# A change to a kernel

A Trainium2 kernel in raw Bass. Each change is traced through the code before it is run; then its result is given, and at the end why.

## The inputs

From the reference program:

~~~python
D_MODEL = 1024
BATCH = 1
SEQ = 512
DEPTH = 1
D_CONV = D_MODEL
CONV_WIDTH = 3
HEAD_DIM = 64
N_HEADS = D_MODEL // HEAD_DIM
N_KV_HEADS = N_HEADS // 8
GROUP = N_HEADS // N_KV_HEADS
WINDOW = 128
BLOCK = 128
N_BUCKETS = 32
MAX_DISTANCE = 128
D_FF = 4 * D_MODEL
EPS = 1e-6
NEG_INF = -1e30
Q_COLS = N_HEADS * HEAD_DIM
KV_COLS = N_KV_HEADS * HEAD_DIM
IN_COLS = 3 * D_CONV + Q_COLS + 2 * KV_COLS + 2 * D_MODEL
SPLITS = (D_CONV, 2 * D_CONV, 3 * D_CONV,
          3 * D_CONV + Q_COLS,
          3 * D_CONV + Q_COLS + KV_COLS,
          3 * D_CONV + Q_COLS + 2 * KV_COLS,
          3 * D_CONV + Q_COLS + 2 * KV_COLS + D_MODEL)
kernel_name = "hybrid_conv_swa_gated_block"
_drawn_inputs = setup_inputs
def setup_inputs(seed: int = 0) -> dict:
    key = jax.random.key(seed)
    ks = jax.random.split(key, 14)
    f32 = jnp.float32
    nrm = lambda k, shape, scale: jax.random.normal(k, shape, f32) * scale
    return {
        "x": nrm(ks[0], (BATCH, SEQ, D_MODEL), 1.0),
        "attn_norm_g": 1.0 + nrm(ks[1], (DEPTH, D_MODEL), 0.05),
        "w_in": nrm(ks[2], (DEPTH, D_MODEL, IN_COLS), D_MODEL ** -0.5),
        "conv_w": nrm(ks[3], (DEPTH, CONV_WIDTH, D_CONV), CONV_WIDTH ** -0.5),
        "w_conv_out": nrm(ks[4], (DEPTH, D_CONV, D_MODEL), D_CONV ** -0.5),
        "attn_sinks": nrm(ks[5], (DEPTH, N_HEADS), 0.5),
        "rel_bias": nrm(ks[6], (N_BUCKETS, N_HEADS), 0.5),
        "w_attn_out": nrm(ks[7], (DEPTH, Q_COLS, D_MODEL), Q_COLS ** -0.5),
        "w_o": nrm(ks[8], (DEPTH, D_MODEL, D_MODEL), D_MODEL ** -0.5),
        "mlp_norm_g": 1.0 + nrm(ks[9], (DEPTH, D_MODEL), 0.05),
        "w_up": nrm(ks[10], (DEPTH, D_MODEL, D_FF), D_MODEL ** -0.5),
        "w_down": nrm(ks[11], (DEPTH, D_FF, D_MODEL), D_FF ** -0.5),
        "final_norm_g": 1.0 + nrm(ks[12], (D_MODEL,), 0.05),
    }
def setup_inputs(seed=0):
    import zlib
    import numpy as np
    out = dict(_drawn_inputs(seed))
    spreads = {}
    factors = {'attn_sinks': 8.0}
    for name, (base, spread) in spreads.items():
        noise = np.random.default_rng([zlib.crc32(name.encode()), seed]).standard_normal(out[name].shape)
        drawn = base * np.exp(spread * noise) if base else spread * noise
        out[name] = __import__('jax').numpy.asarray(drawn.astype(out[name].dtype))
    for name, factor in factors.items():
        out[name] = (out[name] * factor).astype(out[name].dtype)
    return out
~~~

## The kernel

This version passes the check below. Parts that the changes do not touch are left out, as marked.

~~~python
from contextlib import ExitStack
import numpy as np
import concourse.bass as bass
from concourse import mybir
F32 = mybir.dt.float32
F32R = mybir.dt.float32r
ALU = mybir.AluOpType
ACT = mybir.ActivationFunctionType
P = 128
D = 1024
T = 512
KT = D // P
TB = T // P
# ... lines 14 to 27 left out
STAGES = 12
# ... lines 29 to 98 left out
def build(nc, x, attn_norm_g, w_in, conv_w, w_conv_out, attn_sinks, rel_bias, w_attn_out, w_o,
          mlp_norm_g, w_up, w_down, final_norm_g, out):
    ctx = ExitStack()
    with ctx:
# ... lines 103 to 115 left out
        h = place("h", [P, 2, KT, T], F32R)
        qa_at = top[0]
        qa = place("qa", [P, KT, T])
        y = place("y", [P, KT, T])
        ao = place("ao", [P, 4, T], offset=qa_at + 4 * KT * T)
        one_at = top[0]
        bias = place("bias", [P, HEADS, 2 * P])
        qs = place("qs", [P, KT, 2, P], F32R)
# ... lines 124 to 126 left out
        mixed = place("mixed", [P, KT, T], offset=one_at)
        hid = place("hid", [P, KT, T], offset=one_at)
        res = place("res", [P, TB, D], offset=one_at + 4 * KT * T)
        top[0] = max(top[0], one_at + 4 * 2 * KT * T)
# ... lines 131 to 136 left out
        slot_at = [two_at + 2 * KT * T * i for i in range(3)]
        s_hi_tile = [place(f"s_hi_tile{i}", [P, 4, 2 * P], F32R, offset=o) for i, o in enumerate(slot_at)]
        s_lo_tile = [place(f"s_lo_tile{i}", [P, 4, 2 * P], F32R, offset=o + 2 * 4 * 4 * P) for i, o in enumerate(slot_at)]
        top[0] = max(top[0], two_at + 4 * 2 * KT * T)
        raw += [place(f"raw{i}", [P, 1024], offset=two_at + 6 * KT * T + 4 * 1024 * (i - 4)) for i in range(4, 6)]
# ... lines 142 to 150 left out
        b2_sum, b1_sum = (place(n, [P, 4, 2 * P], offset=two_at + 6 * KT * T + o) for n, o in
                          (("b2_sum", 0), ("b1_sum", KT * T)))
# ... lines 153 to 176 left out
        pcol = place("pcol", [P, 5 * KT])
        rbt = place("rbt", [HEADS, BUCKETS])
        rrow_at = top[0]
        prow = place("prow", [5 * KT, P])
# ... lines 181 to 196 left out
        g1, g2 = 0, KT
        bias_rows = nc.dram_tensor("bias_rows", (HEADS, 3 * P), F32)
        h_sums = nc.dram_tensor("h_sums", (4, 2, P, 8 * P), F32)
        pair = [ctx.enter_context(nc.psum_tensor(f"pair{i}", [P, 2, T], F32)) for i in range(4)]
        bank = [pair[i // 2][:, i % 2, :] for i in range(8)]
# ... lines 202 to 204 left out
        B_SC, B_PT, B_PV, B_VT = 2, 4, 6, 7
# ... lines 206 to 217 left out
        par_t, par_ready = sem("par_t"), sem("par_ready")
        sq_done, rms_step, xn_ready, xt_ready = sem("sq_done"), sem("rms_step"), sem("xn_ready"), sem("xt_ready")
# ... lines 220 to 242 left out
        squared, s_sum, s_hi, s_lo = sem("squared"), sem("s_sum"), sem("s_hi"), sem("s_lo")
        prod, drained, gfin_in = sem("prod"), sem("drained"), sem("gfin_in")
        passed = sem("passed")
        root_done, root3_part, root3_done = sem("root_done"), sem("root3_part"), sem("root3_done")
        ss3_ready, fin_step = sem("ss3_ready"), sem("fin_step")
        gained, gained_late = sem("gained"), sem("gained_late")
        out_early, out_late = [sem(f"out_early{b}") for b in range(TB)], sem("out_late")
        def wait(eng, s, value):
            if not isinstance(value, int) or value > 0:
                eng.wait_ge(s, value)
        def wait_apart(eng, s, value):
            wait(eng, s, value)
            if not isinstance(value, int):
                eng.sem_inc(passed, 1)
        def f32(ap):
            return ap.bitcast(F32)
        def cols(start, size):
            return bass.ds(start, size)
        def wait_used(eng, s, i):
            eng.wait_ge(prod, 14 * s + 2 * i + 2)
        def wait_strip(eng, s):
            eng.wait_ge(half_ready[1], s + 1)
        def weights(s, kh, nh):
            if s < 4:
                w, row, col = (w_conv_out, w_attn_out, w_in, w_o)[s], 0, COL_GA if s == 2 else 0
            elif is_up(s):
                w, row, col = w_up, 0, D * (s // 2 - 2)
            else:
                w, row, col = w_down, KT * (s // 2 - 2), 0
            return w.rearrange("(k p) n -> p k n", p=P)[:, cols(row + 4 * kh, 4), col + 512 * nh:col + 512 * nh + 512]
        def home_rows(home):
            return home_raw[home][:, :].rearrange("p (k n) -> p k n", k=4)
        HS = (M7, M6, M5, M3)
        def corner(i, j):
            return res[:, 2 * i:2 * i + 2, 512 * j:512 * j + 512]
        def four_of(t, i, j):
            return t[:, 4 * j:4 * j + 4, 2 * P * i:2 * P * i + 2 * P]
        def a_part(s, i, j):
            return four_of({0: y, 1: qa, 3: mixed}.get(s, hid), i, j)
        def sum_of(s, which):
            return {2: b2_sum, 1: b1_sum}[which] if s < 2 else {2: m2_sum, 1: m1_sum}[which]
        def part_source(s, i):
            return {M1: a_part(s, 0, 0), N2: a_part(s, 0, 1), M6: sum_of(s, 2), M5: sum_of(s, 1),
                    M7: a_part(s, 1, 0), M3: a_part(s, 0, 1), N4: a_part(s, 1, 1)}[i]
        def ao_corner(i, j):
            return four_of(mixed, i, 1) if j else four_of(ao, i, 0)
        def gate_part(i):
            if i == M6:
                return g_hi, g_lo
            if i in HS:
                slot = {M5: 2, M3: 0, M7: 1}[i]
                return s_hi_tile[slot], s_lo_tile[slot]
            a, b = {M1: (0, 0), N2: (0, 1), N4: (1, 1)}[i]
            return [four_of(h[:, part, :, :], a, b) for part in range(2)]
        def four(r):
            return pair[r][:, :, :].rearrange("p a (b n) -> p (a b) n", b=2)
        def early(b):
            return 0 if b < 2 else 1
        block = ctx.enter_context(nc.Block())
        @block.sync
        def _(sp):
            def load_chunk(c, step, it, src):
                its = [it] if isinstance(it, int) else range(it.first, it.end)
                backs = [raw_back(c + step * i) for i in its]
                n = raw_slot(c + step * first_of(it))
                assert all(raw_slot(c + step * i) == n for i in its)
                if backs[0] is not None:
                    wait_apart(sp, lo_ready, at(lambda v: v - min(backs) + 1, c, step, it))
                dst = raw[n][:, :].rearrange("p (k n) -> p k n", k=src.shape[1])
                sp.dma_start(dst, src).then_inc(raw_in[n], 16)
            def load_t(s, step, it, w, col):
                v = w.rearrange("(k p) n -> p k n", p=P)
                for a in range(2):
                    load_chunk(2 * s + a, 2 * step, it, v[:, 4 * a:4 * a + 4, cols(col, SC)])
            for b in range(TB):
                sp.dma_start(xn[:, b, :], x[b * P:(b + 1) * P, :]).then_inc(x_in[b], 16)
            load_t(S_KV, 0, 0, w_in, COL_KV)
            load_t(S_Q, 0, 0, w_in, COL_Q)
            for i in range(1, 3):
                load_t(S_Q + i, 0, 0, w_in, COL_Q + SC * i)
# ... lines 323 to 329 stand in the diff
            with sp.Fori(0, 4) as n:
                it = Pass(n, 0, 4)
                load_t(S_MIX, 3, it, w_in, n * SC + COL_C)
                load_t(S_MIX + 1, 3, it, w_in, n * SC + COL_X)
                load_t(S_MIX + 2, 3, it, w_in, n * SC + COL_B)
            def load_block(s, kh, nh):
                name = f"B{kh + 1}{nh + 1}"
                done = {"B11": b11_in, "B22": b22_in, "B12": b12_in, "B21": b21_in}[name]
                sp.dma_start(home_rows(home_of(s, name)), weights(s, kh, nh)).then_inc(done, 16)
            def load_conv_gate(n):
                load_t(S_OUT + n, 0, 0, w_in, n * SC + COL_GC)
            def load_sum(k):
                for part, t in enumerate(gate_part(HS[k])):
                    sp.dma_start(f32(t[:, :, :]), h_sums[k, part, :, :].rearrange("p (k n) -> p k n", k=4)
                                 ).then_inc(hs_in[k], 16)
            def load_residual(i):
                sp.dma_start(res[:, 2 * i:2 * i + 2, :], x[2 * P * i:2 * P * i + 2 * P, :].rearrange(
                    "(b p) n -> p b n", p=P)).then_inc(res_in[i], 16)
            def load_blocks(s):
                wait_used(sp, s - 1, M1)
                load_block(s, 0, 0)
                wait_used(sp, s - 1, N2)
                load_block(s, 0, 1)
                wait_used(sp, s - 1, M5)
                load_block(s, 1, 0)
                wait_used(sp, s - 1, M3)
                load_block(s, 1, 1)
            load_conv_gate(0)
            load_conv_gate(1)
            wait_strip(sp, S_OUT - 1)
            load_block(0, 0, 1)
            load_block(0, 0, 0)
            load_block(0, 1, 0)
            wait_strip(sp, S_OUT + 1)
            load_block(0, 1, 1)
            sp.wait_ge(hs_out, 16 * 8)
            load_sum(1)
            load_blocks(1)
            load_blocks(2)
            load_sum(2)
            load_sum(3)
            sp.wait_ge(s_sum, 8)
            load_conv_gate(2)
            wait_used(sp, 1, N4)
            load_sum(0)
            sp.wait_ge(t3_in, 16 * 3)
            load_block(3, 0, 1)
            wait_used(sp, 2, M6)
            load_block(3, 0, 0)
            load_block(3, 1, 0)
            load_conv_gate(3)
            wait_used(sp, 2, M5)
            load_residual(0)
            wait_used(sp, 2, M7)
            load_residual(1)
            wait_strip(sp, S_OUT + 3)
            load_block(3, 1, 1)
            for s in range(4, STAGES):
                load_blocks(s)
            sp.wait_ge(squared, 4 * ((STAGES - 4) // 2 - 1) + 2)
            sp.dma_start(gfin[:, :], bass.AP(final_norm_g.tensor, 0, [[0, P], [1, D]])).then_inc(gfin_in, 16)
            def store(eng, b, ch):
                eng.dma_start(out[b * P:(b + 1) * P, 512 * ch:512 * ch + 512],
                              res[:, b, 512 * ch:512 * ch + 512]).then_inc(out_done, 16)
            for b, late in ((0, 1), (0, 0), (1, 1), (1, 0), (2, 1), (2, 0), (3, 1)):
                if late:
                    sp.wait_ge(out_late, b + 1)
                    store(sp, b, 1 - early(b))
                else:
                    sp.wait_ge(out_early[b], 1)
                    store(sp, b, early(b))
            sp.wait_ge(out_done, 16 * 2 * TB)
        @block.gpsimd
        def _(pool):
            g = nc.gpsimd
            g.memset(ident[:, :], 0.0).then_inc(ident_step, 1)
            g.memset(eps[:, :], EPS).then_inc(ident_step, 1)
            pool.wait_ge(ident_step, 2)
            g.affine_select(out=ident[:, :], in_=ident[:, :], compare_op=ALU.not_equal, fill=1.0, base=0,
                            pattern=[[-1, P]], channel_multiplier=1).then_inc(ident_step, 1)
# ... lines 410 to 441 left out
                r = res[:, b, 512 * ch:512 * ch + 512]
                g.tensor_tensor(r, r, gfin[:, 512 * ch:512 * ch + 512], ALU.mult).then_inc(gained, 1)
            pool.wait_ge(gfin_in, 16)
            gain(0)
            gain(1)
        N_ZEROED = 3
        @block.tensor
        def _(pe):
            mm = nc.tensor.matmul
            def transposed_strip(s, step, it, t, tstep, rhs, hooks={}, k_wait=None,
                                 bank_wait=None, by_chunk=False, swapped=False):
                first = first_of(it)
                w = wgt[weight_slot(s + step * first)][:, :, :].rearrange("p c (k n) -> p c k n", k=KT)
                quarters = [(j, e) for j in range(2) for e in range(2)]
                if by_chunk:
                    quarters = [(j, e) for e, j in quarters]
                for q, (j, e) in enumerate(quarters):
                    if e == 0 and t + tstep * first > 0:
                        who = FREES[KINDS[t - 1 + tstep * first]][j]
                        wait(pe, (free_act if who == "A" else free_dve)[j],
                             at(lambda v: frees(who, j, v), t - 1, tstep, it))
                    if e == 0 and bank_wait:
                        bank_wait(j)
                    if j == 0:
                        wait(pe, lo_ready, at(lambda v: 2 * v + e + 1, s, step, it))
                    for k in range(4 * e, 4 * e + 4):
                        if j == 0 and k_wait:
                            k_wait(k)
                        half = cols((1 - j if swapped else j) * P, P)
                        wh, wl = w[:, 0, k, half], w[:, 1, k, half]
                        mm(bank[j][:, :], wh, rhs[:, 0, k, :], start=(k == 0), stop=False)
                        mm(bank[j][:, :], wh, rhs[:, 1, k, :], start=False, stop=False)
                        last = mm(bank[j][:, :], wl, rhs[:, 0, k, :], start=False, stop=(k == KT - 1))
                    if e == 1:
                        last.then_inc(half_ready[j], 1)
                    for f in hooks.get(q, ()):
                        f()
            def scores(n, qd):
                if qd == 0:
                    pe.wait_ge(free_dve[1], 1)
                    wait(pe, qs_ready, 2 * n + 2)
                wait(pe, logits, 4 * n + qd)
                kbs, lo = keys_of(n)
                keys = cols((n + kbs[0] - 1) * P, len(kbs) * P)
                for i in range(4):
                    head = 4 * qd + i
                    acc = bank[B_SC + i // 2][:, 256 * (i % 2) + lo:256 * (i % 2) + 256]
                    q = qs[:, head // 2, head % 2, :]
                    kg = head // (HEADS // KV)
                    mm(acc, q, khi[:, kg, keys], start=True, stop=False)
                    last = mm(acc, q, klo[:, kg, keys], start=False, stop=True)
                last.then_inc(qk_ready, 1)
            def transpose_probs(n, qd):
                wait(pe, p_ready, 4 * n + (qd + 1))
                wait(pe, pt_ready, 8 * n + 2 * qd)
                kbs, _ = keys_of(n)
                for kb in kbs:
                    for i in range(4):
                        c = 2 * (i % 2) + i // 2
                        last = nc.tensor.transpose(bank[B_PT + kb][:, c * P:(c + 1) * P],
                                                   pr[:, qd % 2, i, kb * P:(kb + 1) * P], ident[:, :])
                    last.then_inc(t_ready, 2 // len(kbs))
            def values(n, qd):
                wait(pe, pt_ready, 8 * n + (2 * qd + 2))
                if qd == 0:
                    wait(pe, vs_ready, n + 1)
                wait(pe, pv_out, 4 * n + qd)
                kg = qd // 2
                steps = [(kb, part) for kb in keys_of(n)[0] for part in range(2)]
                for e, (kb, part) in enumerate(steps):
                    last = mm(bank[B_PV][:, :], vs[:, kb, kg, :, :].rearrange("p a d -> p (a d)"), pt[:, part, kb, :],
                              start=(e == 0), stop=(e == len(steps) - 1))
                last.then_inc(pv_ready, 1)
            def x_transpose(b, k):
                return nc.tensor.transpose(bank[k][:, b * P:(b + 1) * P], xn[:, b, k * P:(k + 1) * P], ident[:, :])
            def idle_transposes(n):
                for _ in range(n):
                    nc.tensor.transpose(bank[KT - 2][:, 3 * P:T], ident[:, :], ident[:, :])
            pe.wait_ge(ident_step, 3)
            idle_transposes(28)
# ... lines 522 to 532 stand in the diff
                if b < TB - 1:
                    idle_transposes(4)
            def first_tile(k):
                pe.wait_ge(h_ready, k + 1)
            transposed_strip(S_KV, 0, 0, 0, 0, h, k_wait=first_tile, by_chunk=True, swapped=True)
            def value_transposes():
                pe.wait_ge(free_act[0], 1)
                for b in range(TB):
                    last = nc.tensor.transpose(bank[B_VT][:, b * P:(b + 1) * P], ty[:, 1, b * P:(b + 1) * P],
                                               ident[:, :])
                last.then_inc(vt_done, 1)
            with pe.Fori(0, 2) as i:
                it = Pass(i, 0, 2)
                transposed_strip(S_Q, 2, it, 1, 2, h)
                transposed_strip(S_Q + 1, 2, it, 2, 2, h)
            value_transposes()
            def mixer_block(n, it, before):
                def on(f, m, qd):
                    return lambda: f(m, qd)
                prev = before is not None
                transposed_strip(S_MIX, 3, it, 5, 3, h, hooks={
                    1: [on(values, before, 2)] if prev else [],
                    2: [on(scores, n, 0)] + ([on(transpose_probs, before, 3)] if prev else [])})
                transposed_strip(S_MIX + 1, 3, it, 6, 3, h, hooks={
                    0: ([on(values, before, 3)] if prev else []) + [on(scores, n, 1)],
                    2: [on(transpose_probs, n, 0)],
                    3: [on(scores, n, 2)]})
                transposed_strip(S_MIX + 2, 3, it, 7, 3, h, hooks={
                    0: [on(values, n, 0)],
                    1: [on(transpose_probs, n, 1)],
                    2: [on(scores, n, 3)],
                    3: [on(values, n, 1), on(transpose_probs, n, 2)]})
            mixer_block(0, 0, None)
            with pe.Fori(1, TB) as n:
                mixer_block(n, Pass(n, 1, TB), n - 1)
            def conv_gate_strips(first):
                for n in (first, first + 1):
                    hooks = {1: [lambda: values(3, 2), lambda: transpose_probs(3, 3)], 3: [lambda: values(3, 3)]}
                    transposed_strip(S_OUT + n, 0, 0, 17 + n, 0, h, hooks=hooks if n == 0 else {})
            conv_gate_strips(0)
            def residual_transposes(i, j, r):
                for k in range(4):
                    for b in range(2):
                        last = nc.tensor.transpose(four(r)[:, k, b * P:(b + 1) * P],
                                                   res[:, 2 * i + b, 512 * j + k * P:512 * j + (k + 1) * P], ident[:, :])
                last.then_inc(rt_ready, 1)
            def row_transposes():
                pe.wait_ge(rbc_ready, 1)
                pe.wait_ge(h2_raw, 12)
                for b in range(TB):
                    last = nc.tensor.transpose(bank[7][:, b * P:(b + 1) * P], rbc[:, b, :], ident[:, :])
                last.then_inc(rrow_t, 1)
            def weight_parts(s, i):
                n = unit(s, i)
                thi = high[n % 2][:, :].rearrange("p (k n) -> p k n", k=4)
                tlo = home_lo[home_of(s, MOVING[i])][:, :].rearrange("p (k n) -> p k n", k=4)
                return n, thi, tlo
            def up_product(s, i, fresh, between=None):
                n, whi, wlo = weight_parts(s, i)
                acc = four(region(s, i))
                if s < 2:
                    ahi, alo = s_hi_tile[slot_of(s, i)], s_lo_tile[slot_of(s, i)]
                elif s == 2:
                    ahi, alo = gate_part(i)
                else:
                    ahi, alo = h2_hi[i], h2_lo[i]
                for kind in range(3):
                    if kind == 0:
                        pe.wait_ge(m_hi, n + 1)
                        if s < 2:
                            pe.wait_ge(s_hi, part_no(s, i) + 1)
                        elif s == 2 and i in HS:
                            pe.wait_ge(hs_in[HS.index(i)], 32)
                        elif s == 4:
                            pe.wait_ge(h2_split, i + 1)
                    elif kind == 1:
                        if s < 2:
                            pe.wait_ge(s_lo, part_no(s, i) + 1)
                        elif s == 4:
                            pe.wait_ge(h2_ready, i + 1)
# ... lines 613 to 615 left out
                    for f in range(4):
                        for k in range(4):
                            last = mm(acc[:, f, :], w[:, k, f * P:(f + 1) * P], a_[:, k, :],
                                      start=(fresh and kind == 0 and k == 0 and f % 2 == 0),
                                      stop=(kind == 2 and k == 3), skip_group_check=True)
                        if kind == 2 and f % 2 == 1:
                            last.then_inc(prod, 1)
                    if between and kind == between[0]:
                        between[1]()
            def product(s, i, fresh, between=None):
# ... lines 626 to 631 left out
                for at_, (b, kind) in enumerate(order):
# ... lines 633 to 641 left out
                    for k in range(4):
                        last = mm(pair[region(s, i)][:, b, :], a_[:, k, b * P:(b + 1) * P], w[:, k, :],
                                  start=(fresh and kind == 0 and k == 0), stop=(kind == 2 and k == 3),
                                  skip_group_check=True)
                    if kind == 2:
                        last.then_inc(prod, 1)
# ... lines 648 to 692 left out
            pe.wait_ge(copied, 9)
            up_product(2, M3, False)
            pe.wait_ge(summed, 8)
            up_product(2, N4, False)
            conv_gate_strips(2)
            for s in range(3, STAGES):
                if is_up(s):
                    g = up_no(s)
                    if s == 4:
                        pe.wait_ge(h2_raw, 8)
                    else:
                        pe.wait_ge(relu_done, 4 * ((s - 4) // 2))
                    up_product(s, M1, True, between=(1, corner_21) if s == 4 else None)
                    pe.wait_ge(drained, drained_before(s + 1))
                    up_product(s, N2, True)
                    pe.wait_ge(copied, 3 * g + 1)
                    up_product(s, M6, False)
                    if s == 4:
                        pe.wait_ge(h2_raw, 16)
                    up_product(s, M5, True, between=(0, row_transposes) if s == 4 else None)
                    pe.wait_ge(copied, 3 * g + 2)
                    up_product(s, M7, False)
                    pe.wait_ge(copied, 3 * g + 3)
                    up_product(s, M3, False)
                    pe.wait_ge(summed, 3 * g + 2)
                    up_product(s, N4, False)
                    continue
                base_ = drained_before(s)
                more = 1 if alone(s) else 0
                pe.wait_ge(summed, 3 * up_no(s - 1) + 1)
                product(s, M1, True)
                if s == 3:
                    pe.wait_ge(ao_copied, 1)
                if s == 5:
                    pe.wait_ge(rrow_ready, 1)
                product(s, N2, s < 6)
                pe.wait_ge(drained, base_ + 1)
                product(s, M6, False)
                if s == 3:
                    pe.wait_ge(mix_hi, 4)
                    pe.wait_ge(drained, 2)
                    residual_transposes(0, 0, 0)
                pe.wait_ge(summed, 3 * up_no(s - 1) + 3)
                product(s, M5, True)
                pe.wait_ge(drained, base_ + 2 + more)
                product(s, M7, False)
                pe.wait_ge(drained, base_ + 3 + more)
                product(s, M3, False)
                pe.wait_ge(drained, base_ + 4 + more)
                if s == 3:
                    pe.wait_ge(h2_raw, 4)
                    residual_transposes(1, 1, 0)
                product(s, N4, False, between=(2, corner_12) if s == 3 else None)
        @block.scalar
        def _(act):
            a = nc.scalar.activation
            def slot_free(s, step, it):
                s1 = s + step * first_of(it)
                if s1 < 0:
                    return
                wait(act, half_ready[1], at(lambda v: v + 1, s, step, it))
            def hi_chunks(s, step=0, it=0, chunks=(0, 1)):
                s1 = s + step * first_of(it)
                for e in chunks:
                    c, c1 = 2 * s + e, 2 * s1 + e
                    wait(act, raw_in[raw_slot(c1)], at(lambda v: 16 * raw_uses(v), c, 2 * step, it))
                    if e == 0:
                        slot_free(s - 2, step, it)
                    a(wgt[weight_slot(s1)][:, 0, 1024 * e:1024 * e + 1024], raw[raw_slot(c1)][:, :],
                      ACT.Copy).then_inc(hi_ready, 1)
            act.dma_start(prow[0:KT, :], attn_norm_g.rearrange("a (k p) -> (a k) p", p=P)).then_inc(rows_in, 16)
            act.dma_start(prow[KT:2 * KT, :], mlp_norm_g.rearrange("a (k p) -> (a k) p", p=P)).then_inc(rows_in, 16)
            act.dma_start(prow[2 * KT:5 * KT, :], conv_w.rearrange("a t (k p) -> (a t k) p", p=P)).then_inc(rows_in, 16)
            act.wait_ge(ident_step, 2)
            a(rms[:, 0, 0:1], eps[:, :], ACT.Sqrt)
            for b in range(TB):
                act.wait_ge(x_in[b], 16)
                a(ta[:, :, :].rearrange("p a n -> p (a n)"), xn[:, b, :], ACT.Square,
                  accum_out=ssq[:, b:b + 1]).then_inc(sq_done, 1)
                act.wait_ge(sq_done, b + 1)
# ... lines 773 to 782 stand in the diff
            a(ty[:, 1, :], bank[0][:, :], ACT.Copy).then_inc(free_act[0], 1)
            act.wait_ge(half_ready[1], 1)
            for kg in range(KV):
                for up in range(2):
                    a(khi[HD * up:HD * up + HD, kg, :], bank[1][HD * kg:HD * kg + HD, :], ACT.Copy,
                      scale=SCALE).then_inc(k_hi, 1)
            def sum_high(k):
                act.wait_ge(hs_step, (3, 5, 7, 9)[k])
                a(hs_hi[k][:, :, :], hs_sum[k][:, :, :], ACT.Copy).then_inc(hs_split, 1)
            for m in range(4):
                hi_chunks(S_Q + 1 + m)
                if m:
                    sum_high(m - 1)
                act.wait_ge(half_ready[0], 2 + m)
                a(qa[:, 2 * m, :], bank[0][:, :], ACT.Copy).then_inc(free_act[0], 1)
            sum_high(3)
            def stage_queries(n):
                wait(act, qk_ready, 4 * n)
                act.wait_ge(free_dve[1], frees("D", 1, S_MIX - 1))
                act.wait_ge(free_act[0], frees("A", 0, S_MIX - 1))
                for par in range(2):
                    half = slice(HD * par, HD * par + HD)
                    a(qs[half, :, par, ::-1], qa[half, :, cols(n * P, P)], ACT.Copy).then_inc(qs_hi, 1)
            def stage_values(n):
                if isinstance(n, int):
                    act.wait_ge(v_ready, 1)
                wait(act, pv_ready, 4 * n)
                kbs, _ = keys_of(n)
                blocks = cols(n + kbs[0] - 1, len(kbs))
                a(vs[:, kbs[0]:2, :, 0, :], vnat[:, blocks, :].rearrange("p b (g d) -> p b g d", g=KV),
                  ACT.Copy).then_inc(vs_hi, 1)
            def exponentials(n, qd):
                wait(act, shift_ready, 4 * n + (qd + 1))
                _, lo = keys_of(n)
                for i in range(4):
                    v = pr[:, qd % 2, i, lo:2 * P]
                    a(v, v, ACT.Exp, bias=neg_m[:, qd % 2, i:i + 1], accum_out=den[:, qd % 2, i:i + 1])
                a(snk_d[:, qd % 2, :], snk_d[:, qd % 2, :], ACT.Exp).then_inc(exp_ready, 1)
            def probs_hi(n, qd):
                wait(act, pv_ready, 4 * n + qd)
                kbs, _ = keys_of(n)
                for kb in kbs:
                    wait(act, t_ready, 8 * n + (2 * qd + kb + 1))
                    a(pt[:, 0, kb, :], bank[B_PT + kb][:, :], ACT.Copy).then_inc(pt_hi, 2 // len(kbs))
            def lo_share(n, qd):
                wait(act, pv_ready, 4 * n + (qd + 1))
                a(pv_low[:, :], bank[B_PV][HD:2 * HD, :], ACT.Copy).then_inc(low_out, 1)
            def mixer_block(n, it, before):
                if before is not None:
                    probs_hi(before, 2)
                stage_queries(n)
                hi_chunks(S_MIX + 1, 3, it)
                if before is not None:
                    lo_share(before, 2)
                for j in range(2):
                    act.wait_ge(half_ready[j], at(lambda v: v + 1, 5, 3, it))
                    a(ta[:, j, :], bank[j][:, :], ACT.Copy).then_inc(free_act[j], 1)
                    if j == 0 and before is not None:
                        probs_hi(before, 3)
                hi_chunks(S_MIX + 2, 3, it)
                if before is not None:
                    lo_share(before, 3)
                exponentials(n, 0)
                stage_values(n)
                exponentials(n, 1)
                if before is None:
                    act.wait_ge(hs_out, 16 * 8)
                probs_hi(n, 0)
                hi_chunks(S_MIX + 3, 3, it)
                exponentials(n, 2)
                lo_share(n, 0)
                probs_hi(n, 1)
                lo_share(n, 1)
                exponentials(n, 3)
            mixer_block(0, 0, None)
            with act.Fori(1, TB) as n:
                mixer_block(n, Pass(n, 1, TB), n - 1)
            def conv_gate_of(n, j):
                act.wait_ge(half_ready[j], S_OUT + n + 1)
                if n == 2:
# ... lines 863 to 1067 left out
                if first:
                    h2_high(M7)
                else:
                    square(s, 0)
                high_part(s, M7)
                copy_out(s, zc12, M6, -1.0)
                if first:
                    act.wait_ge(rrow_t, 1)
                    a(rrow[:, :], bank[7], ACT.Copy).then_inc(rrow_ready, 1)
                    h2_high(M3)
                    h2_high(N4)
                    square(s, 0)
                s_high(s + 1, M1)
                high_part(s, M3)
                copy_out(s, zc22, M5)
                high_part(s, N4)
                square(s, 1)
                high_part(s + 1, M1)
                square(s, 2)
                s_high(s + 1, N2)
                high_part(s + 1, N2)
                square(s, 3)
                high_part(s + 1, M6)
                s_high(s + 1, M6)
                high_part(s + 1, M5)
                s_high(s + 1, M5)
                high_part(s + 1, M7)
                s_high(s + 1, M7)
                high_part(s + 1, M3)
                s_high(s + 1, M3)
                if s + 2 >= STAGES:
                    act.wait_ge(s_lo, part_no(STAGES - 1, M5) + 1)
                    for b in range(2):
                        early_squares(b)
                high_part(s + 1, N4)
                s_high(s + 1, N4)
                if s + 2 < STAGES:
                    high_part(s + 2, M1)
            for b in range(2, TB):
                early_squares(b)
            act.wait_ge(ss3_ready, TB)
            a(rms3[:, 0, :], ss3[:, 0, :], ACT.Identity, bias=eps[:, :], scale=1.0 / D).then_inc(root3_part, 1)
            act.wait_ge(root3_part, 1)
            def root_of(b):
                act.wait_ge(drained, drained_before(STAGES - 1) + 6 + b)
                act.wait_ge(ss3_ready, TB + b)
                sum_squares(b, 1 - early(b), 1)
                act.wait_ge(ss3_ready, TB + b + 1)
                a(rms3[:, 1, b:b + 1], ss3[:, 1, b:b + 1], ACT.Sqrt, bias=rms3[:, 0, b:b + 1],
                  scale=1.0 / D).then_inc(root3_done, 1)
            def scale_early(b):
                if b < 2:
                    act.wait_ge(gained, b + 1)
                else:
                    act.wait_ge(gained_late, b - 1)
                act.wait_ge(fin_step, b + 1)
                ch = early(b)
                a(res[:, b, 512 * ch:512 * ch + 512], res[:, b, 512 * ch:512 * ch + 512], ACT.Copy,
                  scale=rms3[:, 2, b:b + 1]).then_inc(out_early[b], 1)
            root_of(0)
            root_of(1)
            scale_early(0)
            root_of(2)
            scale_early(1)
            root_of(3)
            scale_early(3)
            act.wait_ge(out_early[3], 1)
            act.dma_start(out[3 * P:TB * P, 512:D], res[:, 3, 512:D]).then_inc(out_done, 16)
        @block.vector
        def _(dve):
            v = nc.vector
            def lo_chunks(s, step=0, it=0, chunks=(0, 1)):
                s1 = s + step * first_of(it)
                for e in chunks:
                    wait(dve, hi_ready, at(lambda w: 2 * w + e + 1, s, step, it))
                    w = wgt[weight_slot(s1)]
                    v.tensor_tensor(w[:, 1, 1024 * e:1024 * e + 1024], raw[raw_slot(2 * s1 + e)][:, :],
                                    f32(w[:, 0, 1024 * e:1024 * e + 1024]), ALU.subtract).then_inc(lo_ready, 1)
            for b in range(TB):
                dve.wait_ge(root_done, b + 1)
# ... lines 1148 to 1154 stand in the diff
            for k in range(KT):
                if k == KT // 2:
                    lo_chunks(S_KV, chunks=(1,))
                dve.wait_ge(h_hi, k + 1)
                v.scalar_tensor_tensor(out=h[:, 1, k, :], in0=bank[k][:, :], scalar=pcol[:, g1 + k:g1 + k + 1],
                                       in1=f32(h[:, 0, k, :]), op0=ALU.mult, op1=ALU.subtract).then_inc(h_ready, 1)
            lo_chunks(S_Q)
            for kg in range(KV):
                src = slice(HD * kg, HD * kg + HD)
                dve.wait_ge(k_hi, 2 * kg + 2)
                for up in range(2):
                    i = v.scalar_tensor_tensor(out=klo[HD * up:HD * up + HD, kg, :], in0=bank[1][src, :],
                                               scalar=SCALE, in1=f32(khi[src, kg, :]), op0=ALU.mult,
                                               op1=ALU.subtract)
            i.then_inc(free_dve[1], 1)
            def h_part(part, i, j):
                return f32(four_of(h[:, part, :, :], i, j))
            def step_done(n):
                dve.wait_ge(hs_step, n)
            def h_s3():
                v.tensor_tensor(hs_part[:, :, :], h_part(0, 0, 0), h_part(0, 1, 0), ALU.subtract).then_inc(hs_step, 1)
                v.tensor_tensor(hs_sum[0][:, :, :], h_part(1, 0, 0), h_part(1, 1, 0), ALU.subtract).then_inc(hs_step, 1)
                step_done(2)
                v.tensor_tensor(hs_sum[0][:, :, :], hs_part[:, :, :], hs_sum[0][:, :, :], ALU.add).then_inc(hs_step, 1)
            def h_s2():
                step_done(3)
                v.scalar_tensor_tensor(out=hs_sum[1][:, :, :], in0=h_part(0, 1, 1), scalar=-1.0, in1=hs_sum[0][:, :, :],
                                       op0=ALU.mult, op1=ALU.subtract).then_inc(hs_step, 1)
                step_done(4)
                v.tensor_tensor(hs_sum[1][:, :, :], hs_sum[1][:, :, :], h_part(1, 1, 1), ALU.subtract).then_inc(hs_step, 1)
            def h_s1():
                step_done(5)
                v.tensor_tensor(hs_sum[2][:, :, :], h_part(0, 0, 0), hs_sum[1][:, :, :], ALU.add).then_inc(hs_step, 1)
                step_done(6)
                v.tensor_tensor(hs_sum[2][:, :, :], hs_sum[2][:, :, :], h_part(1, 0, 0), ALU.add).then_inc(hs_step, 1)
            def h_s4():
                step_done(5)
                v.tensor_tensor(hs_sum[3][:, :, :], h_part(0, 0, 1), hs_sum[1][:, :, :], ALU.add).then_inc(hs_step, 1)
                step_done(8)
                v.tensor_tensor(hs_sum[3][:, :, :], hs_sum[3][:, :, :], h_part(1, 0, 1), ALU.add).then_inc(hs_step, 1)
            def sum_low(k):
                dve.wait_ge(hs_split, k + 1)
                v.tensor_tensor(hs_lo[k][:, :, :], hs_sum[k][:, :, :], f32(hs_hi[k][:, :, :]), ALU.subtract
                                ).then_inc(hs_ready, 1)
            def query_tile(m):
                dve.wait_ge(half_ready[1], 2 + m)
                v.tensor_copy(qa[:, 2 * m + 1, :], bank[1][:, :]).then_inc(free_dve[1], 1)
            lo_chunks(S_Q + 1)
            h_s3()
            query_tile(0)
            lo_chunks(S_Q + 2)
            h_s2()
            query_tile(1)
            lo_chunks(S_Q + 3)
            h_s1()
            h_s4()
            sum_low(0)
            query_tile(2)
            lo_chunks(S_Q + 4)
            sum_low(1)
            sum_low(2)
            query_tile(3)
            sum_low(3)
            dve.wait_ge(vt_done, 1)
            v.tensor_copy(vnat[:, :, :], bank[B_VT][:, :].rearrange("p (b n) -> p b n", b=TB)).then_inc(v_ready, 1)
            def stage_queries(n):
                for par in range(2):
                    half, other = slice(HD * par, HD * par + HD), slice(HD - HD * par, 2 * HD - HD * par)
                    wait(dve, qs_hi, 2 * n + (par + 1))
                    v.tensor_tensor(qs[other, :, par, ::-1], qa[half, :, cols(n * P, P)], f32(qs[half, :, par, ::-1]),
                                    ALU.subtract).then_inc(qs_ready, 1)
            def stage_values(n):
                wait(dve, vs_hi, n + 1)
                for kb in keys_of(n)[0]:
                    i = v.tensor_tensor(vs[:, kb, :, 1, :],
                                        vnat[:, cols(n + kb - 1, 1), :].rearrange("p b (g d) -> p (b g) d", g=KV),
                                        f32(vs[:, kb, :, 0, :]), ALU.subtract)
                i.then_inc(vs_ready, 1)
            def add_bias(n, qd):
                wait_apart(dve, qk_ready, 4 * n + (qd + 1))
# ... lines 1235 to 1272 left out
            def conv(n, it, j):
# ... lines 1274 to 1277 left out
                def tap(i):
                    return pcol[:, cols(n * 2 + (j + (2 + i) * KT), 1)]
# ... lines 1280 to 1630 left out
            for s in range(4, STAGES, 2):
                last = s + 2 > STAGES - 1
# ... lines 1633 to 1659 left out
                if last:
                    drain(s + 1, 1, 0, 0, N2, ALU.add)
                more = 1 if last else 0
# ... lines 1663 to 1672 left out
                if last:
# ... lines 1674 to 1676 left out
                if last:
# ... lines 1678 to 1715 left out
~~~

## The check

Each version is built for the chip and then run in the instruction-level simulator with its race detector on. The run must end, and the outputs must be finite and agree with the reference within bounds. A version can fail by a data race, a semaphore race, a deadlock, NaN or inf, wrong values, a read of memory that it has not written, or a refusal by the build. The simulator fills memory that was never written with NaN and refuses most reads of bytes that still belong to an earlier tile.

## Change 1, to the kernel above

~~~diff
--- before.py
+++ after.py
@@ -323,7 +323,7 @@
             sp.wait_ge(ext_step, 1 + BUCKETS)
             sp.dma_start(bias_rows[:, :], ext[:, :]).then_inc(bias_out, 16)
             sp.wait_ge(bias_out, 16)
-            sp.wait_ge(xt_ready, TB)
+            sp.wait_ge(xt_ready, KT)
             band = bass.AP(bias_rows, 0, [[1, P], [3 * P, HEADS], [1, 2 * P]])
             sp.dma_start(bias[:, :, :], band).then_inc(bias_in, 16)
             load_t(S_Q + 3, 0, 0, w_in, COL_Q + SC * 3)
@@ -522,11 +522,12 @@
             for b in range(TB):
                 pe.wait_ge(xn_ready, b + 1)
                 for k in range(KT):
-                    if b == 1 and k == KT - 1:
+                    if b == 2 and k == KT - 1:
                         pe.wait_ge(par_ready, 1)
                     last = x_transpose(b, k)
-                last.then_inc(xt_ready, 1)
-                if b == 0:
+                    if b == TB - 1:
+                        last.then_inc(xt_ready, 1)
+                if b == 1:
                     pe.wait_ge(rows_in, 16 * 3)
                     nc.tensor.transpose(bank[KT - 1][:, T - 5 * KT:T], prow[:, :], ident[0:5 * KT, 0:5 * KT]
                                         ).then_inc(par_t, 1)
@@ -773,10 +774,10 @@
                 a(rms[:, 0, b:b + 1], ssq[:, b:b + 1], ACT.Sqrt, bias=eps[:, :], scale=1.0 / D).then_inc(root_done, 1)
             hi_chunks(S_KV, chunks=(0,))
             act.wait_ge(par_ready, 1)
-            act.wait_ge(xt_ready, TB)
             for k in range(KT):
                 if k == KT // 2:
                     hi_chunks(S_KV, chunks=(1,))
+                act.wait_ge(xt_ready, k + 1)
                 a(h[:, 0, k, :], bank[k][:, :], ACT.Copy, scale=pcol[:, g1 + k:g1 + k + 1]).then_inc(h_hi, 1)
             hi_chunks(S_Q)
             act.wait_ge(half_ready[0], 1)
@@ -1148,7 +1149,7 @@
                 v.reciprocal(rms[:, 1, b:b + 1], rms[:, 0, b:b + 1]).then_inc(rms_step, 1)
                 dve.wait_ge(rms_step, b + 1)
                 v.tensor_scalar(xn[:, b, :], xn[:, b, :], rms[:, 1, b:b + 1], None, ALU.mult).then_inc(xn_ready, 1)
-                if b == 0:
+                if b == 2:
                     dve.wait_ge(par_t, 1)
                     v.tensor_copy(pcol[:, :], bank[KT - 1][:, T - 5 * KT:T]).then_inc(par_ready, 1)
             lo_chunks(S_KV, chunks=(0,))
~~~

### Trace

1. The diff in order.
 - SP: the wait on `xt_ready` before the `bias` DMA goes from `TB` (4) to `KT` (8).
 - PE: the `par_ready` wait moves from b == 1 to b == 2, at k = 7. `xt_ready` is now incremented on each of the eight transposes of b = 3, not once per b. The `prow` transpose into `bank[7]` columns 472 to 511 (`par_t`) moves from after b = 0 to after b = 1.
 - ACT: `xt_ready >= TB` before the loop becomes `xt_ready >= k + 1` inside it, ahead of the read of `bank[k]`.
 - DVE: the `par_t` wait and the copy of `bank[7]` into `pcol` move from b = 0 to b = 2.

2. Semaphore totals. `if b == TB - 1: last.then_inc(xt_ready, 1)` sits inside the k loop, so it runs for k = 0..7 at b = 3 and the total is 8. The SP wait for 8 is reachable and means every transpose has completed. The largest ACT wait is 7 + 1 = 8, also reachable. All increments come from one engine, and the Trainium skill's page "TensorE: Matmul & The Clock Gate" states that matmuls start and complete in program order. A value of k + 1 therefore names exactly the transpose (3, k).

3. Does `xt_ready >= k + 1` cover the earlier quarters of `bank[k]`? For k = 0, value 1 arrives after (3, 0), which follows (0, 0), (1, 0) and (2, 0) on PE. For k = 4, value 5 follows (3, 4). For k = 7, value 8 follows (3, 7), and also the `prow` write to the same bank. All 512 columns are final at the read, so this closes for each k.

4. Could the moved parameter transpose deadlock? PE: b = 0 needs `xn_ready` 1; b = 1 needs 2; then `rows_in` 48, from three ACT-queue DMAs issued at the head of ACT's stream; then `par_t` becomes 1. PE b = 2 needs `xn_ready` 3, runs k = 0..6, then waits for `par_ready` 1. DVE: at b = 2 it issues the `tensor_scalar` with `xn_ready` 3 before `dve.wait_ge(par_t, 1)`. That wait depends on PE having passed b = 1, which needs only `xn_ready` 2. The copy then gives `par_ready` 1, PE does (2, 7), and DVE goes on to b = 3. DVE b = 3 needs `root_done` 4; ACT issues that before its own `par_ready` wait. No cycle appears.

5. Bank conflict on `bank[7]` during the `pcol` copy. PE's writes to bank 7 before `par_t` are (0, 7), (1, 7) and the `prow` transpose, all complete at `par_t` = 1. After it PE does `idle_transposes(4)` into `bank[KT - 2]`, which is bank 6, then (2, 0) to (2, 6) in banks 0 to 6. The next bank 7 write, (2, 7), stands behind `pe.wait_ge(par_ready, 1)`. Had the wait stayed at b == 1, PE would have blocked before producing `par_t`; it moved along with the transpose.

6. Are columns 472 to 511 overwritten before the copy? (1, 7) writes columns 128 to 255, before the `prow` transpose anyway. (2, 7) writes 256 to 383, after the copy. (3, 7) writes 384 to 511 over the parameters, also after `par_ready`. The values in `pcol` are those of `prow`.

7. ACT now reads banks while PE is still transposing b = 3. With ACT on bank 0, PE can be in banks 1 to 7; it never returns to bank 0 in this loop. No idle transposes follow b = 3 because `b < TB - 1` fails, so bank 6 gets no late write. The PSUM page makes conflicts a matter of bank and quadrant, and the banks here differ. DVE's read of `bank[k]` stands behind `h_hi >= k + 1`, which ACT raises after its own `xt_ready` wait; ACT and DVE therefore never meet in one bank, since ACT has moved to k + 1 or later.

8. Does the first strip overwrite a bank still being read? `transposed_strip(S_KV, ..., by_chunk=True)` takes (j, e) in the order (0, 0), (1, 0), (0, 1), (1, 1). At (0, 0) and k = 0 it waits for `h_ready` 1, after both reads of bank 0. The first write to bank 1 comes after the k = 3 wait, `h_ready` 4, past both reads of bank 1. PE reaches this code only after all eight transposes, and the strip writes only `bank[j]` for j = 0 and 1, so banks 2 to 7 are untouched by it.

9. ACT may now write `h[:, 0, 0, :]` while PE still reads `xn[:, 3, ...]` for k = 1..7. Does `h` share bytes with `xn`? `h` is placed at its own offset before `qa_at` and `one_at` are taken. The placement of `xn` is left out. The SP wait on `xt_ready` guards `bias`, at `one_at`; that is 16 × 256 × 4 = 16 KiB, the size of `xn` at 4 × 1024 × 4, which suggests `xn` lies there. The printed lines show no overlap with `h`. For `bias`, the new value 8 still covers every read of `xn`; leaving 4 would have meant only (3, 3).

10. ACT's chunk 1 of `S_KV` now runs after `xt_ready` 4 instead of after all transposes. It writes `wgt` columns 1024 to 2047 of the tile whose chunk 0 was already written before that wait. Its `raw_in` wait is unchanged, and DVE's `lo_chunks` still waits for `hi_ready` 2. Nothing printed ties this tile to `xn`.

11. `pcol` readers. ACT keeps `act.wait_ge(par_ready, 1)` ahead of the loop. DVE's `scalar_tensor_tensor` reads `pcol` after `h_hi`, which ACT raised after `par_ready`, so DVE's read of its own earlier write is ordered by a semaphore chain. `prow` must live longer, until after b = 1; any overlay of it in omitted lines cannot be checked, and the printed `rrow` write comes far later.

12. Operands are unchanged in shape and engine. Other waits on `xt_ready` or `par_ready` could stand in omitted lines; none is printed. The riskiest new access is ACT's read of `bank[k]` with PE still in b = 3, closed by `act.wait_ge(xt_ready, k + 1)` and PE's in-order completion. The forecast is a pass, with a small remainder for an unseen overlay that relied on the old full wait.

Verdict before the run: it passes the check (chance of passing: 92 in 100).

### Result

The version passed the check. It also gave the right result on a Trainium2 chip.

## Why change 1 passed

A near version failed with a data race:

~~~text
PsumBankConflict: PSUM bank conflict (core 0): DVE READ(pair3) and the earlier PE WRITE(pair3) both use PSUM bank 7, partitions 0-31, and nothing orders them: the earlier instruction is PE instruction #49 and engine DVE is only synchronized with PE instructions through #37.
Prior Instruction I-604 :  PE Matmult out=[dt.float32@pair3_set+640:[[1024, 128], [1, 128]]] in=[dt.float32@ident_162_set:[[128, 128], [1, 128]], dt.float32@xn_65_set+1920:[[4096, 128], [1, 128]]] start_tensor_calc=True stop_tensor_calc=True is_transpose=True tile_size=(128, 128) tile_position=(0, 0) 
[cut]
~~~

From that version to this one:

~~~diff
--- before.py
+++ after.py
@@ -528,5 +528,5 @@
                     if b == TB - 1:
                         last.then_inc(xt_ready, 1)
-                if b == 0:
+                if b == 1:
                     pe.wait_ge(rows_in, 16 * 3)
                     nc.tensor.transpose(bank[KT - 1][:, T - 5 * KT:T], prow[:, :], ident[0:5 * KT, 0:5 * KT]
~~~

The place easiest to break is `bank[KT - 1]`, bank 7. DVE copies the parameters out of it at b == 2, while PE transposes all four row blocks into the same bank. After `par_t`, PE must not write bank 7 until `par_ready`. In this version the `prow` transpose comes after b = 1, so (0, 7) and (1, 7) are complete at `par_t`. The next write there, (2, 7), stands behind `if b == 2 and k == KT - 1: pe.wait_ge(par_ready, 1)`.

The near version raised `par_t` after b = 0 and kept the wait at b == 2. Nothing ordered its (1, 7) with DVE's copy out of bank 7. The message names that pair: offset `pair3_set+640` is bank 7, column 128, and `xn_65_set+1920` is b = 1, k = 7. The count agrees: 28 + 8 + 1 = 37 is the `prow` transpose, and 37 + 4 + 8 = 49 is (1, 7).

The deciding rule is in the message and on the PSUM page: two engines in one bank and quadrant need an order, even at disjoint columns. Columns 128 to 255 do not meet 472 to 511, yet they conflict. The new per-tile reads on ACT hold through `act.wait_ge(xt_ready, k + 1)` and PE's in-order completion.

The trace in hindsight. The forecast was right. Step 5 decided it: it lists (0, 7), (1, 7) and the `prow` transpose as complete at `par_t`, and finds (2, 7) behind the `par_ready` wait. The near version breaks exactly that list. Step 9 guessed from equal 16 KiB sizes that `xn` lies under `bias`, and steps 10 and 11 left overlays of `wgt` and `prow` open because those lines are left out. The pass settles that the race detector finds no such overlap unordered, and the correct chip run agrees.

To carry over. When a transpose that parks data in a shared PSUM bank, or the copy that drains it, moves between loop trips, list every write to that bank between the producer's signal and the wait for the drain, disjoint columns included, and check that the list is empty.
